# A change to a kernel

A Trainium2 kernel in raw Bass. Each change is traced through the code before it is run; then its result is given, and at the end why.

## The inputs

From the reference program:

~~~python
D_MODEL = 1024
BATCH = 1
SEQ = 256
DEPTH = 2
DEEPNORM_ALPHA = (2 * DEPTH) ** 0.25
DEEPNORM_BETA = (8 * DEPTH) ** -0.25
LN_EPS = 1e-5
RMS_EPS = 1e-6
NUM_BUCKETS = 32
REL_MAX_DIST = 2048
REL_HEADS = 4
GDN_HEADS = 6
GDN_DK = 128
GDN_DV = 128
GDN_CONV = 4
GDN_CHUNK = 64
GDN_QK = GDN_HEADS * GDN_DK
GDN_V = GDN_HEADS * GDN_DV
SWA_CONFIGS = ((128, 1), (512, 4), (2048, 16))
SWA_GROUPS = len(SWA_CONFIGS)
SWA_HEADS = 4
SWA_HEAD_DIM = 64
SWA_BLOCK = 128
SWA_QKV = SWA_GROUPS * SWA_HEADS * SWA_HEAD_DIM
SWA_OUT = SWA_HEADS * SWA_HEAD_DIM
DIFF_HEADS = 4
DIFF_HEAD_DIM = 64
DIFF_QK = DIFF_HEADS * 2 * DIFF_HEAD_DIM
DIFF_V = DIFF_HEADS * 2 * DIFF_HEAD_DIM
Q_BLOCK = 128
GLA_HEADS = 4
GLA_DK = 64
GLA_DV = 128
GLA_GATE_RANK = 16
GLA_GATE_TAU = 16.0
GLA_CHUNK = 64
GLA_QK = GLA_HEADS * GLA_DK
GLA_V = GLA_HEADS * GLA_DV
D_FF = 2816
FFN_CONV = 3
EVEN_SIZES = (GDN_QK, GDN_QK, GDN_V, GDN_V, GDN_HEADS, GDN_HEADS, SWA_QKV, SWA_QKV, SWA_QKV)
N_MIXERS = 2
def setup_inputs(seed=0):
    out = dict(first_inputs(seed))
    for name, value in second_inputs(seed + 1).items():
        if name != "x":
            out[name + "_2"] = value
    return out
def setup_inputs(seed=0):
    import zlib
    import numpy as np
    out = dict(_drawn_inputs(seed))
    spreads = {}
    factors = {'gdn_norm_w': 3.852,
     'diff_lambda': 3.701,
     'diff_norm_w': 2.851,
     'gla_b_gate': 3.303,
     'gla_norm_w': 3.129,
     'ffn_conv_b': 2.767,
     'ret_gn_g_2': 8.0,
     'router_b_2': 4.097}
    for name, (base, spread) in spreads.items():
        noise = np.random.default_rng([zlib.crc32(name.encode()), seed]).standard_normal(out[name].shape)
        drawn = base * np.exp(spread * noise) if base else spread * noise
        out[name] = jnp.asarray(drawn.astype(out[name].dtype))
    for name, factor in factors.items():
        out[name] = (out[name] * factor).astype(out[name].dtype)
    return out
~~~

## The kernel

This version passes the check below. Parts that the changes do not touch are left out, as marked.

~~~python
import math
from contextlib import ExitStack
import numpy as np
import concourse.bass as bass
from concourse import mybir
F32 = mybir.dt.float32
F32R = mybir.dt.float32r
I32 = mybir.dt.int32
ALU = mybir.AluOpType
ACT = mybir.ActivationFunctionType
X = mybir.AxisListType.X
ALPHA = 4 ** 0.25
LAM0 = 0.8 - 0.6 * math.exp(-0.3)
LQ = math.log(128 ** -0.5)
SLOTS = 3
# ... lines 16 to 32 left out
        self.sem, self.at, self.strict = sem, {}, False
# ... lines 34 to 36 left out
    def did(self, *key):
        self.n += 1
        if key:
            self.at[key] = self.n
        return 1
    def note(self, *key):
        self.at[key] = self.n
# ... lines 44 to 47 left out
    def wait_ge(self, sem, v):
        if self.seen.get(id(sem), 0) < v:
            self.seen[id(sem)] = v
            self.e.wait_ge(sem, v)
# ... lines 52 to 82 left out
        self.turn, self.last = {}, {}
# ... lines 84 to 97 left out
def weave(units, steps, width, fill=0):
    left, live, at, out, k = list(range(units)), [], {}, [], 0
# ... lines 100 to 163 left out
def all_slots():
    out, used, last, turn, seen, narrow = {}, {}, {}, 0, [0, 0], 0
# ... lines 166 to 181 left out
        last[i] = name
    return out
PLACE = all_slots()
FIRST = {src: (n, i) for n, ch in CHUNKS.items() for i, (src, _, c) in enumerate(ch) if c == 0}
def consts():
# ... lines 187 to 189 left out
    out, at = [], {}
# ... lines 191 to 194 left out
        at[name] = (sum(x.shape[1] for x in out), a.shape[1])
# ... lines 196 to 231 left out
def offsets(spec):
    at, n = {}, 0
    for name, w in spec:
        at[name] = (n, w)
# ... lines 236 to 241 left out
def emit(nc, ctx, ins, out):
# ... lines 243 to 246 left out
    def sb(name, cols, dt=F32):
        return ctx.enter_context(nc.sbuf_tensor(name, [128, cols], dt))
    def sem(name):
        return ctx.enter_context(nc.semaphore(name))
    masks = kat["m1"][0]
    with ExitStack() as st:
        def over(name, *dims, dt=F32R):
            return st.enter_context(nc.sbuf_tensor(name, [128, *dims], dt))
        over("below_masks", masks, dt=F32)
        xhi = over("xhi", 2, 1024)
# ... lines 257 to 260 left out
    with ExitStack() as st:
        st.enter_context(nc.sbuf_tensor("below_xTs", [128, ncon + 2048], F32))
# ... lines 263 to 282 left out
    psum = ctx.enter_context(nc.psum_tensor("ps", [128, 8, 512], F32))
    scratch = nc.dram_tensor("scratch", [4, 384], F32)
    s_pe, s_dve, s_act, s_pool = sem("pe_done"), sem("dve_done"), sem("act_done"), sem("pool_done")
# ... lines 286 to 293 left out
    ps = Banks([psum[:, i, :] for i in range(8)], (v, a))
# ... lines 295 to 297 left out
    def C(name, lo=0, hi=None):
# ... lines 299 to 307 left out
    xT = xTs[:, :].rearrange("p (k n) -> p k n", k=8)
# ... lines 309 to 322 left out
    def chunk(n, i):
        src, kind, c = CHUNKS[n][i]
        lo = PLACE[src][0] * 4096 + 1024 * c
# ... lines 326 to 333 left out
    def after(i):
        if i < 3:
            return C("lng", 8 * i, 8 * i + 8), C("lnb", 8 * i, 8 * i + 8)
        return lnc[:, 8 * i:8 * i + 8], lnc[:, 64 + 8 * i:72 + 8 * i]
    class Arena:
        def __init__(self, stack, n, cols):
            self.ap, self.top, self.cols = stack.enter_context(nc.sbuf_tensor(f"arena{n}", [128, cols], F32)), 0, cols
# ... lines 341 to 344 left out
    def fr(stack, name, *dims):
        return stack.enter_context(nc.sbuf_tensor(name, [128, *dims], F32R))
    class Mem:
        pass
    E, F, O, B, M, Q = Mem(), [Mem(), Mem()], Mem(), Mem(), [Mem(), Mem()], Mem()
# ... lines 350 to 407 left out
        B.xT = rows(m.ap[:, m.top:m.top + 2048], 8, 256)
# ... lines 409 to 411 left out
    for l in range(2):
        with ExitStack() as st:
            m = Arena(st, 5 + 2 * l, 3470)
            M[l].eids = st.enter_context(nc.sbuf_tensor(f"eids{l}", [128, 8], I32))
# ... lines 416 to 426 left out
            M[l].ringx = st.enter_context(nc.sbuf_tensor(f"ringx{l}", [128, (WIDE - SLOTS) * 4096], F32))
# ... lines 428 to 434 left out
        Q.xT = rows(m.ap[:, m.top:m.top + 2048], 8, 256)
# ... lines 436 to 465 left out
    def tensor():
        def bank(*key, ring=R8):
            ap, before = ps.take(key, ring)
            if before is not None:
                t.wait_ge(*ps.emptied(before))
            return ap
        mm = t.matmul
        def tr(o, i):
            return t.transpose(o, i, ident[0:i.shape[0], 0:i.shape[0]])
        def turn_x(n, h):
            if not n:
                t.wait_ge(s_x[h], 16 if h else 32)
            for kp in range(2):
                if n:
                    t.wait_ge(*v("ln", n - 1, h, kp))
# ... lines 481 to 484 left out
                r.then_inc(s_pe, t.did("xT", n, h, kp))
        def x_transposed(n):
            for h in range(2):
                turn_x(n, h)
        def xT_ready(n, h=1):
            t.wait_ge(*a("xT", n, h))
            if n == 0 or h:
                t.wait_ge(*v("xT", n, h))
        def first_tiles(n, src, tag, xT=xT):
# ... lines 494 to 502 left out
            def ready(h, kp):
                t.wait_ge(*(v if kp == 0 and (n == 0 or h) else a)("xT", n, h, kp))
# ... lines 505 to 537 left out
        def proj_rows(src, tag, cols, halves=(0, 1)):
# ... lines 539 to 558 left out
        def tile_split(n, i, tag, j, ring=R8):
            src, _, c = CHUNKS[n][i]
            _, hi, lo = chunk(n, i)
            b = bank(tag, j, ring=ring)
            t.wait_ge(*v("xsp", n))
            t.wait_ge(*v("split", n, i))
# ... lines 565 to 571 left out
        def rows_split(n, i, tag, ring=R8):
            src = CHUNKS[n][i][0]
            banks = [bank(tag, h, ring=ring) for h in range(2)]
            t.wait_ge(*v("xsp", n))
            for c in range(4):
                _, hi, lo = chunk(n, i + c)
                t.wait_ge(*v("split", n, i + c))
# ... lines 579 to 588 left out
        def down_split(n, tag, i0, high, low, ready, among={}, ring=R8):
# ... lines 590 to 593 left out
            for f, h, cols in order:
                if h == 0 and f in among:
                    among[f]()
                _, hi, lo = chunk(n, i0 + f)
                t.wait_ge(*v("split", n, i0 + f))
# ... lines 599 to 681 left out
        def even():
# ... lines 683 to 743 left out
            for u, k in L2:
                if u is None:
                    conv(12 + k)
                elif k == 1:
# ... lines 748 to 750 left out
            for u, k in GDN:
                if u is None:
# ... lines 753 to 759 left out
            def block(k, h, cols=(0, 1)):
                view = slot(("woe", k // 4), 4)
                for c in cols:
# ... lines 763 to 772 left out
            t.note("early", 0)
# ... lines 774 to 788 left out
        def gdn(u, k):
            th, hg = u // 2, u % 2
            m, tk = E.u[u], slice(th * 128, th * 128 + 128)
# ... lines 792 to 797 left out
            elif k == 1:
                three(("gkk", u), head(6), head(6))
                three(("gqk", u), head(6), head(0))
            elif k == 2:
# ... lines 802 to 825 left out
            elif k == 15 and th == 0:
                t.wait_ge(*v("gua", u))
                three(("gS", u), cs(m["EG"]), cs(m["a"]))
                three(("go", u), cs(m["a"]), cs(m["QK"]))
            elif k == 15:
                t.wait_ge(*v("gwb", u))
                t.wait_ge(*a("gS", hg))
                three(("gu", u), cs(m["E"]), cs(m["vb"]), (cs(m["b"]), cs(Sg)))
            elif k == 16 and th == 1:
                t.wait_ge(*v("gua", u))
                three(("go", u), cs(m["a"]), cs(m["QK"]), (cs(Sg), cs(m["EG"])))
# ... lines 837 to 851 stand in the diff
            order = [(f, h, (0, 1)) for f in range(19) for h in range(2)] \
                + [(f, h, (c,)) for h in range(2) for c in range(2) for f in range(19, 22)]
            for f, h, cols in order:
                t.wait_ge(*v("split", n, 44 + f))
                t.wait_ge(*g("gsp", n, f))
                w = m.w[:, (44 + f) % 4]
                tk = slice(h * 128, h * 128 + 128)
                for c in cols:
                    cc = slice(c * 512, c * 512 + 512)
                    for q, (gj, wj) in enumerate(((0, 0), (0, 1), (1, 0))):
                        r = mm(banks[2 * h + c], m.gsp[:, gj, f, tk], w[:, wj, cc], f == 0 and q == 0, f == 21 and q == 2)
                if f == 21:
                    r.then_inc(s_pe, t.did("dn", n, "half", h, c))
                elif (h, c) == (1, 1):
                    r.then_inc(s_pe, t.did("chunk", n, 44 + f))
            t.note("pre", n)
        def odd():
# ... lines 869 to 873 left out
            for k in range(8):
                r = mm(b[0:16, 0:256], wgd[:, k, :], xT[:, k, :], k == 0, k == 7)
# ... lines 876 to 888 left out
            for u, k in DIFF:
                if u is None:
# ... lines 891 to 910 left out
                    elif kind == "vd":
# ... lines 912 to 928 left out
                elif k == 2:
# ... lines 930 to 934 left out
                elif k == 3:
# ... lines 936 to 984 left out
            tile_split(4, 4, "ps", 4)
# ... lines 986 to 1019 left out
        def moe(l):
# ... lines 1021 to 1048 left out
            def gather(i):
                t.wait_ge(*v("pm", n, i))
                t.wait_ge(*a("xhi", n, 1))
# ... lines 1052 to 1134 left out
            def span(lo, hi):
                for q in range(lo, hi):
                    gate_up(q)
                    if q > lo:
                        scatter(q - 1)
                    turn(q)
                    if q + 1 < hi:
# ... lines 1142 to 1164 left out
        def ret():
            first_tiles(6, ("wr", 0), "pr", Q.xT)
# ... lines 1167 to 1173 left out
            for u, k in RETU:
                if u is None:
# ... lines 1176 to 1189 left out
                elif k == 1:
# ... lines 1191 to 1215 left out
    def vector():
        def tt(o, i, j, op):
            v.own()
            return v.tensor_tensor(o, i, j, op)
        def ts(o, i, s1, s2, op0, op1=None):
            v.own()
            return v.tensor_scalar(o, i, s1, s2, op0, op1)
        def stt(o, i, sc, j, op0, op1):
            v.own()
            return v.stt(o, i, sc, j, op0, op1)
        def copy(o, i):
            v.own()
            return v.tensor_copy(o, i)
        def red(o, i, op=ALU.max, **k):
            v.own()
            return v.reduce(o, i, op, **k)
# ... lines 1232 to 1242 stand in the diff
                            v.wait_ge(*t_done)
                            copy(dst, w).then_inc(s_dve, v.did("free", "xT", n, h, kp))
                        else:
                            v.wait_ge(*t_done)
                            for k in range(4):
# ... lines 1248 to 1261 stand in the diff
        def residual(n, src, gated, h, c):
            xx = x[:, h, c * 512:c * 512 + 512]
            b = src(2 * h + c)
            if gated:
                d = tmpn[:, c * 512:c * 512 + 512]
                tt(d, b, gate[:, c * 512:c * 512 + 512], ALU.mult).then_inc(s_dve, v.did("free", *key_of(n, 2 * h + c)))
                b = d
            v.wait_ge(*g("gx", n))
            stt(xx, xx, ALPHA, b, ALU.mult, ALU.add).then_inc(s_dve, v.did("sum", n, h))
            if not gated:
# ... lines 1272 to 1275 left out
        def variance(n, h):
# ... lines 1277 to 1279 left out
            ts(small[:, 602 + 4 * h:603 + 4 * h], mv[:, 1:2], 1e-5, None, ALU.add).then_inc(s_dve, v.did("var", n, h))
        def normal(n, h):
            v.wait_ge(*g("rstd", n, h))
            for c in range(2):
                xx = x[:, h, c * 512:c * 512 + 512]
                ts(xx, xx, small[:, 600 + 4 * h:601 + 4 * h], small[:, 603 + 4 * h:604 + 4 * h], ALU.subtract, ALU.mult) \
# ... lines 1286 to 1301 left out
        def last_norm(n, src):
# ... lines 1303 to 1312 left out
            gain, bias = lnp[:, 0:1024], lnp[:, 1024:2048]
            stt(x[:, 0, :], x[:, 0, :], small[:, 600:601], gain, ALU.subtract, ALU.mult).then_inc(s_dve, v.did())
            v.wait_ge(*g("rstd", n, 0))
            stt(x[:, 0, :], x[:, 0, :], small[:, 603:604], bias, ALU.mult, ALU.add).then_inc(s_dve, v.did("out", 0))
            v.wait_ge(*a("mean", n))
            v.wait_ge(*g("rstd", n, 1))
            for c in range(2):
                xx, cc = x[:, 1, c * 512:c * 512 + 512], slice(c * 512, c * 512 + 512)
                stt(xx, xx, small[:, 604:605], gain[:, cc], ALU.add, ALU.mult).then_inc(s_dve, v.did())
                stt(xx, xx, small[:, 607:608], bias[:, cc], ALU.mult, ALU.add).then_inc(s_dve, v.did("out", 1 + c))
# ... lines 1323 to 1350 left out
        def evac_rows(tag, h, dst):
            v.wait_ge(*t(tag, h))
            copy(dst, ps(tag, h)[:, 0:dst.shape[1]]).then_inc(s_dve, v.did("free", tag, h))
            v.note(tag, h)
        def even():
# ... lines 1356 to 1358 left out
            x_transposed(0)
            for n in range(12):
# ... lines 1361 to 1368 left out
                if n < 6 or n % 2:
                    v.wait_ge(*t("qb", n))
                    src = ps("qb", n)[:, 0:256]
                    if n < 6:
                        ts(E.qbk[:, n, :], src, 0.125, None, ALU.mult).then_inc(s_dve, v.did("free", "qb", n))
# ... lines 1374 to 1384 left out
            ts(small[:, 24:36], small[:, 24:36], 1.0, None, ALU.add).then_inc(s_dve, v.did())
# ... lines 1386 to 1397 left out
            ts(small[:, 84:96], small[:, 48:60], -1.0, None, ALU.mult).then_inc(s_dve, v.did())
            tt(small[:, 72:84], small[:, 142:154], small[:, 48:60], ALU.subtract).then_inc(s_dve, v.did("gam"))
# ... lines 1400 to 1454 left out
        def swa(u, k):
# ... lines 1456 to 1469 left out
            elif k == 1:
                v.wait_ge(*a("sw_exp", u))
                recip(sm[:, 2:3], sm[:, 1:2]).then_inc(s_dve, v.did())
                ts(sS[:, 0:3 * nk], sS[:, 0:3 * nk], sm[:, 2:3], None, ALU.mult).then_inc(s_dve, v.did("sw_p", u))
            elif k == 2:
# ... lines 1475 to 1484 left out
        def gdn(u, k):
            th, hg = u // 2, u % 2
            m, n0, tk = E.u[u], 6 * th + 3 * hg, slice(th * 128, th * 128 + 128)
# ... lines 1488 to 1492 left out
            elif k == 1:
# ... lines 1494 to 1496 left out
                tt(v3(m["E"]), k3("ident"), v3(m["E"]), ALU.subtract).then_inc(s_dve, v.did("gdE", u))
                tt(v3(m["DT"]), v3(m["LT"]), k3("m2"), ALU.mult).then_inc(s_dve, v.did("gL", u, 0))
            elif k == 2:
# ... lines 1500 to 1506 left out
            if 2 <= k <= 13:
# ... lines 1508 to 1512 left out
                else:
# ... lines 1514 to 1518 left out
                    tt(m["E"], m["E"], b, ALU.subtract).then_inc(s_dve, v.did("free", "gAE", u, lev))
                    v.note("gEn", u, lev + 1)
                    if lev < 5:
                        tt(m["D"], m["D"], ps("gEA", u, lev)[:, 0:384], ALU.subtract) \
# ... lines 1523 to 1527 left out
            elif k == 14:
                ts(m["b"], src("gw", u), -1.0, None, ALU.mult).then_inc(s_dve, v.did("free", "gw", u))
                v.note("gwb", u)
            elif k == 15 and th == 0 or k == 16 and th == 1:
                copy(E.oT[:, 3 * hg:3 * hg + 3, tk], v3(src("go", u))).then_inc(s_dve, v.did("free", "go", u))
                v.note("go", u)
        def low_half(n, i):
            if i < len(CHUNKS[n]):
                part, hi, lo = chunk(n, i)
                v.wait_ge(*a("hi", n, i))
                v.tensor_tensor(lo, part, hi.bitcast(F32), ALU.subtract).then_inc(s_dve, v.did("split", n, i))
        def ffn_split(l, i):
# ... lines 1540 to 1544 left out
            v.wait_ge(*a("hi", n, i))
            if i < 44:
                hi, lo = (w[:, q].rearrange("p (k n) -> p k n", k=8) for q in range(2))
                part = view[:, :, c * 128:c * 128 + 128]
            else:
                hi, lo, part = w[:, 0], w[:, 1], view[:, c, :]
            v.tensor_tensor(lo, part, hi.bitcast(F32), ALU.subtract).then_inc(s_dve, v.did("split", n, i))
            if i + 1 == len(FCH) or FCH[i + 1][0:2] != FCH[i][0:2]:
                v.note("used", src)
        def ffn_first(l):
            v.wait_ge(*t("early", 2 * l))
            v.wait_ge(*a("early", 2 * l))
            v.wait_ge(*g("early", 2 * l))
            for i in range(4):
                ffn_split(l, i)
# ... lines 1560 to 1566 stand in the diff
                if i:
                    split(i + 3)
                j, c = i // 4, i % 4
                f = 2 * j + c if c < 2 else 22 + 2 * j + c - 2
                gg = 2 * j + c % 2
                y = m.yg[gg % 4][:, 256 * (c // 2):256 * (c // 2) + 256]
                b, w = ps("up", n, i), C(f"fw{l}")
                v.wait_ge(*a("up", n, i))
# ... lines 1575 to 1577 left out
                v.note("free", "up", n, i)
                v.note("up", n, i)
            for i in range(47, 66):
                split(i)
            norm(n, lambda i: ps("dn", n, i), False)
        def odd():
            stage_begins(1)
            x_transposed(2, after(1))
            for n in range(16):
                if n < 4 or n in (8, 9):
                    dst = O.qc[:, n, :] if n < 4 else O.glv[:, n - 8, :]
                    v.wait_ge(*t("po", n))
                    ts(dst, ps("po", n)[:, 0:256], 0.125, None, ALU.mult).then_inc(s_dve, v.did("free", "po", n))
# ... lines 1591 to 1597 left out
            tt(small[:, 204:205], small[:, 203:204], small[:, 202:203], ALU.subtract).then_inc(s_dve, v.did())
            ts(small[:, 205:206], small[:, 204:205], -LAM0, None, ALU.add).then_inc(s_dve, v.did())
            ts(small[:, 206:207], C("dnw"), 1.0 - LAM0, None, ALU.mult).then_inc(s_dve, v.did())
            Bq = O.Bc.rearrange("p (n t m) -> p n t m", n=2, t=2)
            for u, k in DIFF:
                if u is not None:
# ... lines 1604 to 1610 left out
                if k == 8:
                    tt(O.kdT, bc(Bq[:, :, 0, 127:128], [128, 2, 128]), Bq[:, :, 0, :], ALU.subtract).then_inc(s_dve, v.did("kd"))
# ... lines 1613 to 1642 left out
            v.note("early", 2)
            ffn_first(1)
            norm(2, lambda i: ps(("dn", 2), i), False)
        def gates():
# ... lines 1647 to 1651 left out
            for m in range(2):
                ts(O.la[:, m * 256:m * 256 + 256], ps("lga")[:, m * 256:m * 256 + 256], C("lbg", m, m + 1), -1.0, ALU.add, ALU.mult) \
# ... lines 1654 to 1658 left out
            ts(O.la, O.la, -1.0 / 16, None, ALU.mult).then_inc(s_dve, v.did())
            for i in range(4):
                sl = slice(i * 128, i * 128 + 128)
                v.own()
                v.e.tensor_tensor_scan(O.Bc[:, sl], ones[:, :], O.la[:, sl], 0.0, ALU.mult, ALU.add).then_inc(s_dve, v.did("Bc"))
        def diff(u, k):
# ... lines 1665 to 1676 left out
            elif k == 1:
                v.wait_ge(*a("df_exp", u))
                recip(sm[:, 4:6], sm[:, 2:4]).then_inc(s_dve, v.did())
                ts(sm[:, 5:6], sm[:, 5:6], small[:, 205:206], None, ALU.mult).then_inc(s_dve, v.did())
                ts(sS[:, 0:nk], sS[:, 0:nk], sm[:, 4:5], None, ALU.mult).then_inc(s_dve, v.did())
# ... lines 1682 to 1684 left out
        def gla_exponents(i):
            if 0 < i < 8:
# ... lines 1687 to 1690 left out
                tt(ev[:, 0], bs[:, :, sz:2 * sz], bc(ref, [128, nb, sz]), ALU.subtract).then_inc(s_dve, v.did())
                tt(ev[:, 1], bc(ref, [128, nb, sz]), bs[:, :, 0:sz], ALU.subtract).then_inc(s_dve, v.did("gle", i))
# ... lines 1693 to 1703 left out
        def gla_masked(i):
            if 0 <= i < 8:
                sz = LEVELS[i]
                mask = bc(K("ident" if sz == 0 else f"m{sz}").rearrange("p (a n) -> p a n", a=1), [128, 2, 128])
                for th in range(2):
                    dst = (O.acc[th] if sz == 0 else O.mt[th]).rearrange("p (m a n) -> p m a n", m=2, a=2)
# ... lines 1710 to 1716 left out
        def sb_stage():
# ... lines 1718 to 1721 left out
            def q_tile(j, c):
                if c < 2:
                    n = 4 * j + c
                    v.wait_ge(*t("ps", n))
                    ts(B.qk[:, 2 * j + c, :], ps("ps", n)[:, 0:256], 0.125, None, ALU.mult).then_inc(s_dve, v.did("free", "ps", n))
# ... lines 1727 to 1735 left out
            for u, k in SBU:
# ... lines 1737 to 1752 left out
                elif k == 2:
                    base, n = (u % 2) * 64, u // 2
                    v.wait_ge(*t("sbo", u))
                    o, hi = ps("sbo", u)[base:base + 64, 0:256], B.ohi[base:base + 64, n, :]
                    copy(hi, o).then_inc(s_dve, v.did())
                    tt(B.olo[base:base + 64, n, :], o, hi.bitcast(F32), ALU.subtract).then_inc(s_dve, v.did("free", "sbo", u))
# ... lines 1759 to 1763 left out
        def moe(l):
            n, m = 5 + 2 * l, M[l]
            stage_begins(n - 1)
            cols = after(n - 1)
# ... lines 1768 to 1770 left out
            def low(h):
                v.wait_ge(*a("xhi", n, h))
                tt(m.xl[h], x[:, h, :], m.xh[h].bitcast(F32), ALU.subtract).then_inc(s_dve, v.did("xlo", n, h))
# ... lines 1774 to 1784 left out
            tt(tv(Pn), tv(L), t1(q[:, 0:2]), ALU.subtract).then_inc(s_dve, v.did("Pn", n))
# ... lines 1786 to 1793 left out
            def first(dst, src, w, wts, mx):
                red(mx, src).then_inc(s_dve, v.did())
                tt(dst, src, t1(mx, w), ALU.is_equal).then_inc(s_dve, v.did())
                tt(dst, dst, wts, ALU.mult).then_inc(s_dve, v.did())
                red(q[:, 72:74], dst).then_inc(s_dve, v.did())
                tt(dst, dst, t1(q[:, 72:74], w), ALU.is_equal).then_inc(s_dve, v.did())
            sel = q[:, 64:72]
            first(tv(sel), tv(q[:, 56:64]), 4, tv(K("g4")), q[:, 74:76])
            ts(sel, sel, 1.0, 1e30, ALU.subtract, ALU.mult).then_inc(s_dve, v.did())
# ... lines 1803 to 1806 left out
            tt(q[:, 80:82], q[:, 78:80], q[:, 76:78], ALU.subtract).then_inc(s_dve, v.did("top", n))
            v.wait_ge(*a("top", n))
            ts(q[:, 82:84], q[:, 80:82], 1.0, None, ALU.add).then_inc(s_dve, v.did())
# ... lines 1810 to 1819 left out
            ts(m.rk, ps("cnt", n)[:, 0:32], 1.0, None, ALU.subtract).then_inc(s_dve, v.did())
            def seats(i):
# ... lines 1822 to 1825 left out
                for weighted in (False, True):
                    for j, pair in enumerate(GROUPS[i]):
                        for e in range(2):
                            p, o = PAIR[pair][e % len(PAIR[pair])], 128 * j + 64 * e
                            for h in range(2):
                                chosen, rank, weight = where(l, p, h)
                                dst, by, key = (m.pw, weight, "pw") if weighted else (m.pm, chosen, "pm")
                                v.tensor_scalar(dst[:, h, o:o + 64], K("iota")[:, 0:64], rank, by, ALU.is_equal, ALU.mult) \
                                    .then_inc(s_dve, v.did(key, n, i))
            def again(j):
                mx = q[:, 90:91]
                ts(ov, m.rem, 64.5, None, ALU.is_gt).then_inc(s_dve, v.did())
                tt(wv, ov, K("e16")[:, 0:16], ALU.mult).then_inc(s_dve, v.did())
                red(mx, wv).then_inc(s_dve, v.did())
                ts(hot, wv, mx, None, ALU.is_equal).then_inc(s_dve, v.did())
# ... lines 1841 to 1848 left out
                ts(mx, mx, -1.0, 16.0, ALU.mult, ALU.add).then_inc(s_dve, v.did())
                ts(mx, mx, 15.0, None, ALU.min).then_inc(s_dve, v.did())
                copy(m.eids[:, j:j + 1], mx).then_inc(s_dve, v.did("eids", n, j))
                if j == 0:
                    red(mx, m.rem).then_inc(s_dve, v.did())
                    ts(mx, mx, 64.5, None, ALU.is_gt).then_inc(s_dve, v.did())
# ... lines 1855 to 1900 left out
            ts(rkx, ps("cnt", n)[:, 0:32], 1.0, None, ALU.subtract).then_inc(s_dve, v.did())
# ... lines 1902 to 1919 left out
        def ret():
# ... lines 1921 to 1931 left out
            ts(ang, ang, K("freq"), None, ALU.mult).then_inc(s_dve, v.did())
            for name, dst, shift in (("sin", Q.cs[:, 256:512], 0.0), ("cos", Q.cs[:, 0:256], 0.25)):
                ts(kq, ang, 1.0 / (2 * math.pi), shift, ALU.mult, ALU.add).then_inc(s_dve, v.did())
                copy(ki, kq).then_inc(s_dve, v.did())
                copy(kq, ki).then_inc(s_dve, v.did())
                stt(dst, kq, -c1, ang, ALU.mult, ALU.add).then_inc(s_dve, v.did())
                stt(dst, kq, -c2a, dst, ALU.mult, ALU.add).then_inc(s_dve, v.did())
                stt(dst, kq, -c2b, dst, ALU.mult, ALU.add).then_inc(s_dve, v.did())
                if shift:
                    ts(dst, dst, math.pi / 2, None, ALU.add).then_inc(s_dve, v.did())
                ts(dst, dst, math.pi, -math.pi, ALU.min, ALU.max).then_inc(s_dve, v.did(name))
# ... lines 1943 to 1950 left out
            def centered(j, halves=(0, 1)):
                for h in halves:
# ... lines 1953 to 1956 left out
                    ts(mean, mean, 1.0 / 256, None, ALU.mult).then_inc(s_dve, v.did())
                    tt(Q.vr[:, h, 512 * j:512 * j + 512].rearrange("p (e n) -> p e n", e=2), b,
                       bc(mean.rearrange("p (e n) -> p e n", n=1), [128, 2, 256]), ALU.subtract).then_inc(s_dve, v.did("free", tag, h))
# ... lines 1960 to 1972 left out
            def gated_low(f):
                u, d = f // 2, f % 2
                v.wait_ge(*a("ghi", f))
                tt(Q.glo[:, f, :], Q.gT[:, f, :], Q.ghi[:, u + 8 * d, :].bitcast(F32), ALU.subtract) \
                    .then_inc(s_dve, v.did("gsplit", f))
            i = 28
            for u, k in RETU:
                if u is None:
# ... lines 1981 to 2002 left out
                elif k == 2:
# ... lines 2004 to 2026 left out
    def scalar():
        def act(o, i, f, **k):
            a.own()
            return a.activation(o, i, f, **k)
        def copy(o, i):
            return act(o, i, ACT.Copy)
        def tables(name):
            a.e.preload_act_table_set(name)
        def stage_begins(n):
# ... lines 2036 to 2049 stand in the diff
                            copy(dst, w).then_inc(s_act, a.did("free", "xT", n, h, kp))
                        else:
                            for k in range(4):
                                f = 4 * kp + k
                                act(dst[:, k, :], w[:, k, :], ACT.Identity, scale=cols[0][:, f:f + 1], bias=cols[1][:, f:f + 1]) \
                                    .then_inc(s_act, a.did())
# ... lines 2056 to 2062 stand in the diff
        def high_half(n, i):
            if i < len(CHUNKS[n]):
                part, hi, _ = chunk(n, i)
                src, _, c = CHUNKS[n][i]
                a.wait_ge(*half_arrived(src, c // 2))
                if i >= 4:
                    a.wait_ge(*t("part", n, i - 4))
                a.activation(hi, part, ACT.Copy).then_inc(s_act, a.did("hi", n, i))
        def rms(key, dst, bank, scale, eps, add=None):
            a.wait_ge(*t(*key))
            act(dst, bank, ACT.Ln, scale=scale, bias=epsc[eps]).then_inc(s_act, a.did("free", *key))
            if add is None:
                act(dst, dst, ACT.Exp, scale=-0.5).then_inc(s_act, a.did(*key))
            else:
                act(dst, dst, ACT.Exp, scale=-0.5, bias=epsc[add]).then_inc(s_act, a.did(*key))
        def evac_rows(tag, h, dst):
            a.wait_ge(*t(tag, h))
            copy(dst, ps(tag, h)[:, 0:dst.shape[1]]).then_inc(s_act, a.did("free", tag, h))
# ... lines 2081 to 2087 left out
        def even():
            a.wait_ge(*v("eps"))
            x_transposed(0)
# ... lines 2091 to 2103 left out
            act(small[:, 24:36].rearrange("p (t n) -> p t n", t=2), ba[:, :, 0:6], ACT.Exp, scale=-1.0) \
# ... lines 2105 to 2107 left out
            act(small[:, 108:120], small[:, 108:120], ACT.Exp, scale=-1.0).then_inc(s_act, a.did())
            act(small[:, 108:120], small[:, 108:120], ACT.Ln, bias=1.0).then_inc(s_act, a.did("dt_ln"))
# ... lines 2110 to 2113 left out
            for u, k in SWA:
                if u is None:
# ... lines 2116 to 2120 left out
                if k == 0:
                    a.wait_ge(*v("sw_max", u))
                    act(sS[:, 0:128 * nt], sS[:, 0:128 * nt], ACT.Exp, bias=sm[:, 0:1], accum_out=sm[:, 1:2]) \
                        .then_inc(s_act, a.did("sw_exp", u))
                elif k == 2 and th:
# ... lines 2126 to 2130 left out
                elif k == 3:
# ... lines 2132 to 2142 left out
            for u, k in L2:
                if u is None:
# ... lines 2145 to 2154 left out
            for u, k in GDN:
                if u is not None:
# ... lines 2157 to 2175 left out
            a.note("early", 0)
            a.note("pre", 0)
        def conv(k):
            a.wait_ge(*t("conv", k))
            act(E.QT[:, k, :], ps("conv", k)[:, 0:256], ACT.Copy, scale=C("gconv", 4 * k + 3, 4 * k + 4)) \
                .then_inc(s_act, a.did("conv", k))
        def gdn(u, k):
            th, hg = u // 2, u % 2
            m, n0 = E.u[u], 6 * th + 3 * hg
            if k == 0:
                a.wait_ge(*v("gdDT", u))
                act(m["EG"], ps("gdB", u)[:, 0:384], ACT.Exp).then_inc(s_act, a.did("free", "gdB", u))
                for i in range(3):
                    d = m["DT"][:, i * 128:i * 128 + 128]
                    act(d, d, ACT.Exp, bias=small[:, 84 + n0 + i:85 + n0 + i]).then_inc(s_act, a.did("gdDT", u))
# ... lines 2191 to 2203 left out
        def ffn(l):
            n, m = 1 + 2 * l, F[l]
            fw, fb = C(f"fw{l}"), C(f"fb{l}")
            def high(i):
                name, j, c = FCH[i]
                src = (name, l, j) if name != "wdl" else (name, l)
                view = slot(src, 8 if i < 44 else width(src) // 1024)
                a.wait_ge(*arrived(src))
                if i >= 4:
                    a.wait_ge(*t("chunk", n, i - 4))
                w = m.w[:, i % 4, 0]
                if i < 44:
                    w, part = w.rearrange("p (k n) -> p k n", k=8), view[:, :, c * 128:c * 128 + 128]
                else:
                    part = view[:, c, :]
                a.activation(w, part, ACT.Copy).then_inc(s_act, a.did("hi", n, i))
            def later(i):
                j, c = i // 4, i % 4
                gg = 2 * j + c % 2
                buf = m.yg[gg % 4]
                if c < 2:
                    a.wait_ge(*v("up", n, i))
                    act(buf[:, 0:256], buf[:, 0:256], ACT.Silu).then_inc(s_act, a.did("silu", n, gg))
                else:
                    a.wait_ge(*g("gm", n, gg))
                    copy(m.gsp[:, 0, gg, :], buf[:, 256:512]).then_inc(s_act, a.did("gsh", n, gg))
            tables("silu_and_others")
            a.wait_ge(*t("early", n - 1))
            a.wait_ge(*v("early", n - 1))
            a.wait_ge(*g("early", n - 1))
# ... lines 2234 to 2256 stand in the diff
            def tile(n):
                a.wait_ge(*t("po", n))
                dst = O.qc[:, n, :] if n < 8 else O.glv[:, n - 8, :] if n < 12 else O.rT[:, (n - 12) * 256:(n - 11) * 256]
                copy(dst, ps("po", n)[:, 0:256]).then_inc(s_act, a.did("free", "po", n))
                a.note("po", n)
            tables("natural_log_exp_and_others")
            stage_begins(1)
            x_transposed(2, after(1))
# ... lines 2265 to 2268 left out
            act(O.Bc, O.Bc, ACT.Exp, scale=-1.0).then_inc(s_act, a.did())
            act(O.Bc, O.Bc, ACT.Ln, bias=1.0).then_inc(s_act, a.did("la_ln"))
# ... lines 2271 to 2277 left out
            for u, k in DIFF:
                if u is None:
# ... lines 2280 to 2290 left out
                    elif kind == "vd":
# ... lines 2292 to 2307 left out
                if k == 0:
                    a.wait_ge(*v("df_max", u))
                    for c in range(2):
                        p = sS[:, c * nk:c * nk + nk]
                        act(p, p, ACT.Exp, bias=sm[:, c:c + 1], accum_out=sm[:, 2 + c:3 + c]).then_inc(s_act, a.did("df_exp", u))
                elif k == 2:
# ... lines 2314 to 2318 left out
                elif k == 3:
# ... lines 2320 to 2327 left out
            a.note("early", 2)
            a.note("pre", 2)
        def sb_stage():
            tables("natural_log_exp_and_others")
            stage_begins(3)
            x_transposed(4, after(3), (xth, xtl), xT=B.xT)
# ... lines 2334 to 2339 left out
                    copy(B.qk[:, 6 + 2 * j + c, :], ps("ps", n)[:, 0:256]).then_inc(s_act, a.did("free", "ps", n))
# ... lines 2341 to 2346 left out
            for u, k in SBU:
                if u is None:
# ... lines 2349 to 2361 left out
                if k == 0:
# ... lines 2363 to 2366 left out
                    act(az, az, ACT.Exp, scale=-1.0).then_inc(s_act, a.did())
                    act(az, az, ACT.Ln, bias=1.0).then_inc(s_act, a.did("sbl", u))
# ... lines 2369 to 2376 left out
        def moe(l):
            n, m = 5 + 2 * l, M[l]
            stage_begins(n - 1)
            cols = after(n - 1)
# ... lines 2381 to 2387 left out
            act(m.xh[1], x[:, 1, :], ACT.Copy).then_inc(s_act, a.did("xhi", n, 1))
# ... lines 2389 to 2401 left out
            def gathered(i):
                w = 128 * len(GROUPS[i])
                for c in (0, 2):
                    b = ps("xg", n, i, c)
                    a.wait_ge(*t("xg", n, i, c))
                    for f in (2 * c, 2 * c + 1):
                        a.activation(m.xg[:, f, 0:w], b[:, 256 * (f % 2):256 * (f % 2) + w], ACT.Identity, scale=cols[0][:, f:f + 1],
                                     bias=cols[1][:, f:f + 1]).then_inc(s_act, a.did("free", "xg", n, i, c))
# ... lines 2410 to 2535 left out
        act(small[:, 604:605], small[:, 608:609], ACT.Copy, scale=-1.0 / 1024).then_inc(s_act, a.did("mean", 7))
        act(spare, x[:, 1, :], ACT.Square, bias=small[:, 604:605], accum_out=small[:, 609:610]).then_inc(s_act, a.did())
        act(small[:, 606:607], small[:, 609:610], ACT.Identity, scale=1.0 / 1024, bias=epsc[1e-5]).then_inc(s_act, a.did("var", 7))
# ... lines 2539 to 2547 left out
    def gpsimd():
# ... lines 2549 to 2557 left out
        def rows_applied(n):
            g.wait_ge(s_row, 32 * n)
            g.wait_ge(*v("xT", n, 1))
            if n in (1, 3):
                g.wait_ge(*v("xsp", n))
            if n in (5, 7):
                g.wait_ge(*a("xhi", n, 1))
                g.wait_ge(*v("h", n, 0))
            for h in range(2):
                g.wait_ge(*t("xT", n, h, 1))
                if n == 6:
                    g.wait_ge(*v("split", n, 19 + 4 * h))
                g.tensor_tensor(x[:, h, :], x[:, h, :], lnp[:, 0:1024], ALU.mult).then_inc(s_pool, g.did())
                if n == 6:
                    g.wait_ge(*v("split", n, 21 + 4 * h))
# ... lines 2573 to 2582 left out
        def ffn(l):
# ... lines 2584 to 2586 left out
            for gg in range(22):
                buf = m.yg[gg % 4]
                y, i = buf[:, 256:512], 4 * (gg // 2) + 2 + gg % 2
                g.wait_ge(*v("up", n, i))
# ... lines 2591 to 2660 left out
    def sync():
        def load(name, src):
            i, _, old = PLACE[name]
            if name[0] in NARROW:
                for h in range(2):
                    if old in FIRST:
                        n, first = FIRST[old]
                        s.wait_ge(*t("part", n, first + 2 * h + 1))
                    else:
                        s.wait_ge(*(t("used", old) if ("used", old) in t.at else v("used", old)))
                    lo = 2048 * h
                    s.dma_start(ring[:, i * 4096 + lo:i * 4096 + lo + 2048], src[:, lo:lo + 2048]).then_inc(s_half[2 * i + h], 16)
                return
            if i < SLOTS:
                dst = ring[:, i * 4096:i * 4096 + width(name)]
            else:
                dst = M[name[1]].ringx[:, (i - SLOTS) * 4096:(i - SLOTS) * 4096 + 4096]
# ... lines 2678 to 2821 left out
~~~

## The check

Each version is built for the chip and then run in the instruction-level simulator with its race detector on. The run must end, and the outputs must be finite and agree with the reference within bounds. A version can fail by a data race, a semaphore race, a deadlock, NaN or inf, wrong values, a read of memory that it has not written, or a refusal by the build. The simulator fills memory that was never written with NaN and refuses most reads of bytes that still belong to an earlier tile. The race detector takes semaphore waits and drains, with what follows from them, as order. Queue order serves between TensorE's matmuls and transposes, except in the row-tile case below; on another engine it does not order a compute instruction's write after an earlier compute instruction's read, whatever the distance. It also counts as data races, when nothing orders them, two engines on one PSUM bank and 32-partition quadrant, reads included; two matmuls from different row tiles of one tiling mode into one bank and quadrant; and two Pool instructions in which different Q7 cores both read or both write the same 16 partitions, the cores being counted from each operand's start partition. A wait on an engine's compute instruction covers its earlier compute instructions. Most reads of SBUF or PSUM bytes last written under another tensor's name are refused, padding included.

## Change 1, to the kernel above

~~~diff
--- before.py
+++ after.py
@@ -837,15 +837,29 @@
         def ffn(l):
             n, m = 1 + 2 * l, F[l]
             x_transposed(n)
-            for i in range(44):
+            def product(i, b, k, wj, xj, first=False, last=False):
+                w = m.w[:, i % 4].rearrange("p j (k n) -> p j k n", k=8)
+                return mm(b[:, 0:256], w[:, wj, k, :], m.xsp[:, xj, k, :], first, last)
+            early = [bank("up", n, i) for i in range(2)]
+            for i, b in enumerate(early):
+                t.wait_ge(*v("split", n, i))
+                for k in range(8):
+                    t.wait_ge(*a("xhi", n, 0, k // 4))
+                    t.wait_ge(*a("xhi", n, 1, k))
+                    product(i, b, k, 0, 0, first=k == 0)
+                    product(i, b, k, 1, 0)
+            for i, b in enumerate(early):
+                for k in range(8):
+                    t.wait_ge(*v("xsp", n, k // 4))
+                    r = product(i, b, k, 0, 1, last=k == 7)
+                r.then_inc(s_pe, t.did("up", n, i))
+                t.note("chunk", n, i)
+            for i in range(2, 44):
                 t.wait_ge(*v("split", n, i))
                 b = bank("up", n, i)
-                w = m.w[:, i % 4].rearrange("p j (k n) -> p j k n", k=8)
                 for k in range(8):
-                    if i == 0 and k % 4 == 0:
-                        t.wait_ge(*v("xsp", n, k // 4))
                     for q, (wj, xj) in enumerate(((0, 0), (0, 1), (1, 0))):
-                        r = mm(b[:, 0:256], w[:, wj, k, :], m.xsp[:, xj, k, :], k == 0 and q == 0, k == 7 and q == 2)
+                        r = product(i, b, k, wj, xj, k == 0 and q == 0, k == 7 and q == 2)
                 r.then_inc(s_pe, t.did("up", n, i))
                 t.note("chunk", n, i)
             banks = [bank("dn", n, i) for i in range(4)]
@@ -1232,11 +1246,11 @@
         def recip(o, i):
             v.own()
             return v.reciprocal(o, i)
-        def x_transposed(n, cols=None, split=None, xT=xT):
+        def x_transposed(n, cols=None, split=None, xT=xT, direct=False):
             for h in range(2):
                 for kp in range(2):
                     dst = xT[:, 4 * kp:4 * kp + 4, h * 128:h * 128 + 128]
-                    if (kp == 0) if cols is None else (h == 1 and kp == 0):
+                    if (kp == 0) if cols is None else (h == 1 and (kp == 0 or direct)):
                         w = ps("xT", n, h, kp).rearrange("p (k n) -> p k n", k=4)
                         t_done = t("xT", n, h, kp)
                         if cols is None:
@@ -1248,14 +1262,16 @@
                                 f = 4 * kp + k
                                 ts(dst[:, k, :], w[:, k, :], cols[0][:, f:f + 1], cols[1][:, f:f + 1], ALU.mult, ALU.add) \
                                     .then_inc(s_dve, v.did())
+                            if direct:
+                                v.wait_ge(*a("xhi", n, 1, 4 * kp + 3))
                             v.note("free", "xT", n, h, kp)
                         v.note("xT", n, h)
                         v.note("xT", n, h, kp)
                     if split is not None:
                         hi, lo = (ap[:, 4 * kp:4 * kp + 4, h * 128:h * 128 + 128] for ap in split)
-                        if h == 1 and kp == 0:
+                        if h == 1 and kp == 0 and not direct:
                             copy(hi, dst).then_inc(s_dve, v.did())
-                        else:
+                        elif h == 0 or not direct:
                             v.wait_ge(*a("xhi", n, h, kp))
                         tt(lo, dst, hi.bitcast(F32), ALU.subtract).then_inc(s_dve, v.did("xsp", n))
                         v.note("xsp", n, kp)
@@ -1560,7 +1576,7 @@
         def ffn(l):
             n, m = 1 + 2 * l, F[l]
             stage_begins(n - 1)
-            x_transposed(n, after(n - 1), (m.xsp[:, 0], m.xsp[:, 1]))
+            x_transposed(n, after(n - 1), (m.xsp[:, 0], m.xsp[:, 1]), direct=True)
             def split(i):
                 ffn_split(l, i)
             for i in range(44):
@@ -2036,14 +2052,21 @@
             a.wait_ge(*t("pre", n))
             a.wait_ge(*v("pre", n))
             a.wait_ge(*g("pre", n))
-        def x_transposed(n, cols=None, split=None, halves=None, xT=xT):
+        def x_transposed(n, cols=None, split=None, halves=None, xT=xT, direct=False):
             for h in range(2):
                 if h and halves is not None:
                     act(halves[0], x[:, 0, :], ACT.Copy).then_inc(s_act, a.did("xhi", n, 0))
                 for kp in range(2):
                     dst = xT[:, 4 * kp:4 * kp + 4, h * 128:h * 128 + 128]
                     on_v = (kp == 0) if cols is None else (h == 1 and kp == 0)
-                    if not on_v:
+                    if direct and h == 1:
+                        w = ps("xT", n, h, kp).rearrange("p (k n) -> p k n", k=4)
+                        a.wait_ge(*t("xT", n, h, kp))
+                        for k in range(4):
+                            f = 4 * kp + k
+                            act(split[0][:, f, 128:256], w[:, k, :], ACT.Identity, scale=cols[0][:, f:f + 1],
+                                bias=cols[1][:, f:f + 1]).then_inc(s_act, a.did("xhi", n, 1, f))
+                    elif not on_v:
                         w = ps("xT", n, h, kp).rearrange("p (k n) -> p k n", k=4)
                         a.wait_ge(*t("xT", n, h, kp))
                         if cols is None:
@@ -2056,7 +2079,7 @@
                             a.note("free", "xT", n, h, kp)
                         a.note("xT", n, h)
                         a.note("xT", n, h, kp)
-                if split is not None:
+                if split is not None and not (direct and h == 1):
                     for kp in range(h, 2):
                         at = (slice(None), slice(4 * kp, 4 * kp + 4), slice(h * 128, h * 128 + 128))
                         copy(split[0][at], xT[at]).then_inc(s_act, a.did("xhi", n, h, kp))
@@ -2234,23 +2257,29 @@
             for i in range(4):
                 high(i)
             stage_begins(n - 1)
-            x_transposed(n, after(n - 1), (m.xsp[:, 0], m.xsp[:, 1]))
-            for i in range(44):
-                if i:
-                    high(i + 3)
+            x_transposed(n, after(n - 1), (m.xsp[:, 0], m.xsp[:, 1]), direct=True)
+            def evacuate(i):
                 j, c = i // 4, i % 4
                 f = 2 * j + c if c < 2 else 22 + 2 * j + c - 2
                 gg = 2 * j + c % 2
-                if i:
-                    later(i - 1)
                 a.wait_ge(*t("up", n, i))
                 if c < 2 and gg >= 4:
                     a.wait_ge(*g("gsp", n, gg - 4))
                 y = m.yg[gg % 4][:, 256 * (c // 2):256 * (c // 2) + 256]
                 act(y, ps("up", n, i)[:, 0:256], ACT.Identity, scale=fw[:, 3 * f + 2:3 * f + 3], bias=fb[:, f:f + 1]) \
                     .then_inc(s_act, a.did("up", n, i))
+            for i in range(43):
+                if i:
+                    high(i + 3)
+                    later(i - 1)
+                evacuate(i)
+            high(46)
+            evacuate(43)
+            high(47)
+            later(42)
+            high(48)
             later(43)
-            for i in range(47, 66):
+            for i in range(49, 66):
                 high(i)
             a.note("pre", n)
         def odd():
~~~

### Trace

1. The hunks, in order.
- Tensor `ffn`: tiles i = 0, 1 take two `up` banks early, run hi·hi and lo·hi products behind `a("xhi", ...)`, then hi·lo behind `v("xsp", n, k // 4)`; tiles 2..43 lose the `xsp` wait.
- Vector `x_transposed`: new flag `direct`; VectorE now evacuates both (h=1, kp=0) and (h=1, kp=1) from `ps("xT", n, h, kp)`.
- Vector, next hunk: adds `v.wait_ge(*a("xhi", n, 1, 4 * kp + 3))` after the four `ts`; drops `copy(hi, dst)` and the `xhi` wait for h=1.
- Vector `ffn`: passes `direct=True`.
- Scalar `x_transposed`: for h=1 ScalarE reads `ps("xT", n, 1, kp)` and writes `split[0][:, f, 128:256]`, keys `("xhi", n, 1, f)`, f = 0..7.
- Scalar, next hunk: the SBUF hi copies are skipped for h=1.
- Scalar `ffn`: `direct=True`; the tail order becomes high(46), evacuate(43), high(47), later(42), high(48), later(43), high(49..65).

2. Readers of the transpose bank for n=1, h=1, kp=0. TensorE fills it in `turn_x` and signals `r.then_inc(s_pe, t.did("xT", n, h, kp))`.
Before the change exactly one engine read each such bank. VectorE took it when `(h == 1 and kp == 0)`, ScalarE when `not on_v`.
After the change VectorE's condition is `(h == 1 and (kp == 0 or direct))`, true for kp = 0 and 1. It does `v.wait_ge(*t_done)` and four `ts(dst[:, k, :], w[:, k, :], ...)` with `w = ps("xT", n, h, kp)`, k = 0..3, 128 fp32 columns each.
ScalarE under `if direct and h == 1` does `a.wait_ge(*t("xT", n, h, kp))` and four `act(split[0][:, f, 128:256], w[:, k, :], ...)` on the same `w`.
4 × 128 fp32 = 512 columns = 2 KiB, one whole bank of `psum[:, i, :]`. Both engines write 128-partition SBUF tiles from it, so both read all four quadrants.

3. Is ScalarE's read ordered against VectorE's read of that bank?
VectorE before its first `ts` on (1,0): waits on `t("xT", 1, 1, 0)` and, from the h=0 trips, `a("xhi", 1, 0, 0)` and `a("xhi", 1, 0, 1)`. Those are ScalarE's h=0 SBUF copies, which stand before the h=1 `act`s in ScalarE's stream, so they cover none of them.
The new wait `a("xhi", n, 1, 4 * kp + 3)` stands after the `for k in range(4)` loop of `ts`. It holds back the `free` note and `tt(lo, ...)`, not the four PSUM reads.
ScalarE before its h=1 `act`s: `stage_begins(n - 1)` waits `v("pre", 0)`, an earlier point; inside `x_transposed` the only waits are on `t`. `a.own()` by its name and its use in every `act` concerns ScalarE's own instructions; its body is left out. No wait on a VectorE `xT` key is printed in this branch.
So for (1,0) neither stream waits for the other. The Trainium skill, PSUM — Partial Sum Buffer, states that two different engines on one bank and quadrant collide, a ScalarE read with a VectorE read included, even on disjoint columns. The check counts that pair as a data race. This is a finding: unordered VectorE and ScalarE reads of the bank of `("xT", 1, 1, 0)`.

4. The same question for kp=1. VectorE has passed `a("xhi", 1, 1, 3)`, covering ScalarE's f = 0..3, which read the kp=0 bank. Its four `ts` then read the kp=1 bank, while ScalarE's f = 4..7 read that bank after `t("xT", 1, 1, 1)` only. The wait for f=7 again comes after the `ts`. A second unordered pair; both repeat for l=1, n=3.

5. Keys at build time. ScalarE records `("xhi", n, 0, 0)`, `("xhi", n, 0, 1)` through `for kp in range(h, 2)` at h=0, and `("xhi", n, 1, 0..7)`. TensorE asks `a("xhi", n, 0, k // 4)` = 0 or 1 and `a("xhi", n, 1, k)` = 0..7; VectorE asks 3 and 7. All are recorded. `v("xT", n, 1)`, waited on in `rows_applied`, is still noted by VectorE. `("free", "xT", n, 1, 1)` moves from ScalarE to VectorE; `Banks` gets `(v, a)` and its lookup is left out.

6. Release of the bank. `v.note("free", "xT", n, h, kp)` stores `self.n`, the count of the fourth `ts`. The wait on `xhi` adds no increment, so a TensorE wait on that count does not pass through it. Does TensorE cover ScalarE's reads otherwise? The two `early` banks are taken right after four `xT` banks from ring `R8`, and before tile 2 TensorE has waited `a("xhi", n, 1, 7)`, which covers all eight ScalarE reads. If the ring has eight banks in turn, the `xT` banks return only at later tiles, behind that wait. The ring's definition is left out; no finding rests on it.

7. Operands of the early products. Product (0,0) and (1,0) read `m.xsp[:, 0, k, :]`, all 256 columns: 0:128 behind `a("xhi", n, 0, k // 4)`, 128:256 behind `a("xhi", n, 1, k)`. Weights hi and lo sit behind `v("split", n, i)`, whose `tensor_tensor` follows `a("hi", n, i)`. Product (0,1) reads `m.xsp[:, 1, k, :]` behind `v("xsp", n, k // 4)`; `note` overwrites, so the key is the h=1 `tt`, covering h=0 too. `tt(lo, dst, hi...)` at h=1 reads `hi` after the wait for f = 3 or 7. Tiles 2..43 follow the wait `v("xsp", n, 1)` at k=4 of the early loop. These reads are closed.

8. Accumulation. Bank 0: `first` at k=0 on product (0,0), 16 products, then 8 more with `last` at k=7: 24, as before. Tile 1's start flag falls on its own bank, so it clears no bits of tile 0's bank. Values: hi comes from ScalarE's scale-and-bias, `dst` from VectorE's; lo = dst − hi, so hi + lo still equals `dst`.

9. The scalar tail, for a cycle. Loop i=42 runs high(45), later(41), evacuate(42). high(46) waits `t("chunk", n, 42)`; evacuate(43) waits `t("up", n, 43)`, which needs `split` 43, issued long before. i=43: j=10, c=3, gg=21, buffer `yg[1][:, 256:512]`, earlier read by later(35) for gg=17, at the same distance as before. high(47) waits chunk 43, met. later(42) waits `g("gm", n, 20)`, needing `v("up", n, 42)`; VectorE does split(45), up 42, split(46), up 43, with `hi` 45 and 46 already issued. high(48) waits `t("chunk", n, 44)`: f=0 of the down loop needs `split` 44 and `g("gsp", n, 0)`, both independent of later(43). No cycle shows. high(4) after tile 0's chunk note: TensorE needs only `xhi`, `xsp` and splits 0, 1 from `ffn_first`, all earlier.

10. Weighing. Keys, accumulation and the tail order show no fault on the printed lines. The pair in step 3 has no ordering wait on any schedule, since the only cross wait stands after VectorE's reads, and it is met at the start of the first `ffn`, before step 4's pair and the release question of step 6. The forecast is a data race on the PSUM bank of `("xT", 1, 1, 0)` between VectorE's `ts` and ScalarE's `act`.

Verdict before the run: it fails with a data race (chance of passing: 4 in 100).

### Result

The version failed with a data race.

~~~text
PsumBankConflict: PSUM bank conflict (core 0): DVE READ(ps) and the earlier Activation READ(ps) both use PSUM bank 4, partitions 0-31, and nothing orders them: the earlier instruction is Activation instruction #171 and engine DVE is only synchronized with Activation instructions through #169.
Prior Instruction I-13952 : ACT Activation wait:S[act_done]>=164 out=[dt.float32r@xsplit_f0_set+384:[[4096, 128], [1, 128]]] in=[dt.float32@ps_set+2176:[[4096, 128], [1, 128]], dt.float32@cp_sb_set+606:[[1293, 128], [1, 1]], dt.float32@cp_sb_set+542:[[1293, 128], [1, 1]], 0] func=ActivationFunctionType.Identity  update:S[act_done]++1
Current Instruction I-10127 : DVE TensorScalarPtr wait:S[dve_done]>=311 out=[dt.float32@xTs_set+128:[[2048, 128], [1, 128]]] in=[dt.float32@ps_set+2048:[[4096, 128], [1, 128]], dt.float32@cp_sb_set+541:[[1293, 128], [1, 1]], dt.float32@cp_sb_set+605:[[1293, 128], [1, 1]]] op0=AluOpType.mult reverse0=False op1=AluOpType.add reverse1=False apply_transpose=False is_tensor_scalar_addr=False is_scalar_tensor_tensor=False is_tensor_tensor_scan=False negate_second_output=False  update:S[dve_done]++1
~~~

## Trying a fix

Step 3 found it: offset 2048 is column 0 of bank 4, VectorE's `ts` at k=0; offset 2176 is ScalarE's `act` at k=1, #171, while DVE is synchronized through #169. The `xhi` wait must precede the four `ts`, for both kp, keeping ScalarE's high half first.

~~~diff
--- before.py
+++ after.py
@@ -1259,10 +1259,10 @@
                         else:
                             v.wait_ge(*t_done)
+                            if direct:
+                                v.wait_ge(*a("xhi", n, 1, 4 * kp + 3))
                             for k in range(4):
                                 f = 4 * kp + k
                                 ts(dst[:, k, :], w[:, k, :], cols[0][:, f:f + 1], cols[1][:, f:f + 1], ALU.mult, ALU.add) \
                                     .then_inc(s_dve, v.did())
-                            if direct:
-                                v.wait_ge(*a("xhi", n, 1, 4 * kp + 3))
                             v.note("free", "xT", n, h, kp)
                         v.note("xT", n, h)
~~~

VectorE now reads each h=1 bank after ScalarE's four reads, in both layers, and the `free` count, being the fourth `ts`, then covers ScalarE too. The `tt` still follows the wait. No cycle arises, since those `act`s wait on TensorE and ScalarE's own work, not on these `ts`. The remaining risk is a later fault the first run never reached, in the early products or the reordered tail; steps 7 to 9 found none. Chance of passing: 89 in 100.

The patched version passed the check.

The pass confirms that waiting for ScalarE's four reads before VectorE's four is enough order, and that no second fault stood behind it under the check (the patched version was not run on a chip). It cures the fault. It gives up VectorE's and ScalarE's overlap on one bank, which was never allowed; ScalarE's direct high half and the early products stay. No run tested the kp=1 pair or layer 1 alone.

## Why change 1 failed

The rule comes from the check and from the Trainium skill, PSUM — Partial Sum Buffer: two engines on one bank and quadrant, with nothing to order them, can collide, reads and disjoint columns included. The earlier kernel had the same `ts`, but `if not on_v` kept ScalarE off that bank. That page reports an error status and mostly wrong read data on trn2 when such reads overlap, so the failing version could return wrong data on a chip (not run).

The trace in hindsight. Step 3 decided it: it found that the new wait "stands after the `for k in range(4)` loop". Three side remarks were false. Step 1 says that tiles 2..43 lose the `xsp` wait, but the old wait stood under `if i == 0 and k % 4 == 0`, so those tiles never had one. Step 3 says that the new wait holds back the `free` note, but the note is recorded at build with the count of the fourth `ts`, as step 6 has it, and the wait does not change that count. Step 9 says that evacuate(43) overwrites what later(35) read "at the same distance as before", but evacuate(43) now stands before later(42) and no longer after it. The forecast rests on none of them.

The result confirms the pair at (1,0). The kp=1 pair of step 4 was not reached in the failing run; the moved wait, for f=7 there, orders it as well.

The release doubt of step 6 falls away in the patched version: the `free` count is that of the fourth `ts`, which now comes after ScalarE's reads, so a wait on it covers both engines.

Steps 3 (`a.own()`), 5 (`Banks`), 6 (`R8`) and 9 (what `g("gm", ...)` and `g("gsp", ...)` wait on) rested on left-out lines. The patched version keeps the tail order of step 9, and its run ended, so no deadlock lay there.

To carry over. When a change gives a PSUM bank a second reading engine, check that waits or drains, with what follows from them, order each read of that bank and quadrant by one engine against each read by the other; a wait after the reading loop does not do so, and unordered reads of different columns can still collide.
